# A change to a kernel

A Trainium2 kernel in Tile. Each change is traced through the code before it is run; then its result is given, and at the end why.

## The inputs

From the reference program:

~~~python
D_MODEL = 1024
BATCH = 1
SEQ = 2048
DEPTH = 1
D_MIX = D_MODEL
CONV_CH = D_MIX // 2
CONV_WIDTH = 31
FOX_HEADS = 8
FOX_HEAD_DIM = 64
FOX_WIDTH = FOX_HEADS * FOX_HEAD_DIM
Q_BLOCK = 128
N_MEM = 256
MEM_HEADS = 4
MEM_HEAD_DIM = 128
MEM_INNER = MEM_HEADS * MEM_HEAD_DIM
D_FF = 4 * D_MODEL
EPS = 1e-6
NEG_INF = -1e30
IN_COLS = 2 * CONV_CH + 3 * FOX_WIDTH + FOX_HEADS
kernel_name = "hymba_conformer_fox_sandwich_memory"
_drawn_inputs = setup_inputs
def setup_inputs(seed: int = 0) -> dict:
    key = jax.random.key(seed)
    ks = jax.random.split(key, 24)
    nrm = lambda k, shape, fan_in: jax.random.normal(k, shape, jnp.float32) * (fan_in ** -0.5)
    gain = lambda k, shape: 1.0 + 0.05 * jax.random.normal(k, shape, jnp.float32)
    small = lambda k, shape: 0.02 * jax.random.normal(k, shape, jnp.float32)
    L = DEPTH
    return {
        "x": jax.random.normal(ks[0], (BATCH, SEQ, D_MODEL), jnp.float32),
        "mem": jax.random.normal(ks[1], (BATCH, N_MEM, D_MODEL), jnp.float32),
        "norm_mix_pre": gain(ks[2], (L, D_MODEL)),
        "norm_mix_post": gain(ks[3], (L, D_MODEL)),
        "w_in": nrm(ks[4], (L, D_MODEL, IN_COLS), D_MODEL),
        "b_forget": jax.random.uniform(ks[5], (L, FOX_HEADS), jnp.float32, 1.0, 5.0),
        "conv_w": nrm(ks[6], (L, CONV_WIDTH, CONV_CH), CONV_WIDTH),
        "conv_b": small(ks[7], (L, CONV_CH)),
        "conv_ln_g": gain(ks[8], (L, CONV_CH)),
        "conv_ln_b": small(ks[9], (L, CONV_CH)),
        "w_out": nrm(ks[10], (L, D_MIX, D_MODEL), D_MIX),
        "norm_mem_pre": gain(ks[11], (L, D_MODEL)),
        "norm_mem_post": gain(ks[12], (L, D_MODEL)),
        "norm_memkv": gain(ks[13], (L, D_MODEL)),
        "w_mq": nrm(ks[14], (L, D_MODEL, MEM_INNER), D_MODEL),
        "w_mk": nrm(ks[15], (L, D_MODEL, MEM_INNER), D_MODEL),
        "w_mv": nrm(ks[16], (L, D_MODEL, MEM_INNER), D_MODEL),
        "w_mo": nrm(ks[17], (L, MEM_INNER, D_MODEL), MEM_INNER),
        "norm_mlp_pre": gain(ks[18], (L, D_MODEL)),
        "norm_mlp_post": gain(ks[19], (L, D_MODEL)),
        "w_up": nrm(ks[20], (L, D_MODEL, D_FF), D_MODEL),
        "w_down": nrm(ks[21], (L, D_FF, D_MODEL), D_FF),
    }
def setup_inputs(seed=0):
    import zlib
    import numpy as np
    out = dict(_drawn_inputs(seed))
    spreads = {}
    factors = {'conv_ln_b': 4.148}
    for name, (base, spread) in spreads.items():
        noise = np.random.default_rng([zlib.crc32(name.encode()), seed]).standard_normal(out[name].shape)
        drawn = base * np.exp(spread * noise) if base else spread * noise
        out[name] = __import__('jax').numpy.asarray(drawn.astype(out[name].dtype))
    for name, factor in factors.items():
        out[name] = (out[name] * factor).astype(out[name].dtype)
    return out
~~~

## The kernel

This version passes the check below. Parts that the changes do not touch are left out, as marked.

~~~python
from contextlib import ExitStack, contextmanager
import numpy as np
import concourse.bass as bass
import concourse.tile as tile
from concourse import mybir
from concourse._compat import with_exitstack
from concourse.masks import make_identity
F32 = mybir.dt.float32
F32R = mybir.dt.float32r
AF = mybir.ActivationFunctionType
ALU = mybir.AluOpType
AX = mybir.AxisListType
PSUM = bass.MemoryType.PSUM
DRAM = bass.MemoryType.DRAM
P = 128
S = 2048
D = 1024
KT = D // P
TC = 512
NCH = S // TC
HALF = 1024
NH = 8
DH = 64
CONV = 31
PAD = CONV - 1
CCH = 512
NMEM = 256
MH = 4
DFF = 4096
EPS = 1e-6
NEG = -1e30
# ... lines 32 to 46 stand in the diff
    pinned = False
    def __init__(self, tc, engine):
        self.tc, self.engine = tc, engine
    def __getattr__(self, name):
        op = getattr(self.engine, name)
        def issue(*args, **kw):
            ins = op(*args, **kw)
            if Engine.pinned:
                self.tc.keep_in_program_order(ins)
            return ins
        return issue
class Trunk:
    def __init__(self, ctx, tc, ins, out):
# ... lines 60 to 67 left out
        self.sb = pool("sb")
        self.pp = pool("ps", space=PSUM)
        self.dr = pool("dr", space=DRAM)
    def _t(self, pool, shape, dt, tag, bufs, name):
        self.n += 1
        return pool.tile(shape, dt, name=f"{name}_{self.n}", tag=tag, bufs=bufs)
    def tile(self, tag, shape, dt=F32, name="t"):
        return self._t(self.sb, shape, dt, tag, BUFS[tag], name)
    def ps(self, tag, shape=(P, TC)):
        return self._t(self.pp, list(shape), F32, tag, BUFS[tag], tag)
    def st(self, shape, dt=F32, name="st"):
        return self._t(self.sb, shape, dt, "st", 12, name)
    def dram(self, shape, dt=F32, name="d"):
        self.n += 1
        return self.dr.tile(shape, dt, name=f"{name}_{self.n}", tag=f"{name}_{self.n}")
# ... lines 83 to 88 left out
    def load(self, dst, src):
        self.nc.gpsimd.dma_start(dst, src)
    def store(self, dst, src):
        self.nc.sync.dma_start(dst, src)
    def add(self, out, a, b):
        self.v.tensor_tensor(out=out, in0=a, in1=b, op=ALU.add)
    def mul(self, out, a, b):
        self.v.tensor_tensor(out=out, in0=a, in1=b, op=ALU.mult)
    def split(self, hi, lo, x):
        self.a.copy(hi, x)
        self.v.tensor_tensor(out=lo, in0=x, in1=hi.bitcast(F32), op=ALU.subtract)
    def scaled_split(self, hi, lo, x, s):
        self.a.activation(hi, x, AF.Copy, scale=s)
        self.v.scalar_tensor_tensor(
            out=lo, in0=x, scalar=s, in1=hi.bitcast(F32), op0=ALU.mult, op1=ALU.subtract)
    def weight(self, src, shape, into=None, g=MAIN):
        with self.ahead(SCHED["hw"]):
            raw = self.tile("wr", [P] + shape, F32, "wr")
            self.nc.sync.dma_start(raw, src)
            if into is None:
# ... lines 109 to 111 left out
            self.split(hi, lo, raw)
        return hi, lo
    def wtiles(self, src, g=MAIN):
        wh, wl = self.weight(src, [KT, P], g=g)
        return [(wh[:, k], wl[:, k]) for k in range(KT)]
    def mm3(self, ps, lhs, rhs, first=True, last=True):
        mm = self.nc.tensor.matmul
        n = len(lhs)
        for j, ((ah, al), (bh, bl)) in enumerate(zip(lhs, rhs)):
            mm(ps, ah, bh, start=first and j == 0, stop=False)
            mm(ps, ah, bl, start=False, stop=False)
            mm(ps, al, bh, start=False, stop=last and j == n - 1)
    def square_sum(self, ss, x, first, tag):
# ... lines 125 to 129 left out
        self.add(ss, ss, sq)
    def token_mean(self, ss, mean):
        n = ss.shape[1] // P
        ps = self.ps("stat")
# ... lines 134 to 136 left out
    def token_rstd(self, ss, mean):
        n = ss.shape[1] // P
        r = self.st([P, 4], name="rstd")[:, :n]
        self.a.activation(r, self.token_mean(ss, mean), AF.Sqrt, bias=self.eps, scale=1.0)
        self.v.reciprocal(r, r)
        return r
    def spread(self, r):
        n = r.shape[1]
        ps = self.ps("stat")
        for t in range(n):
            self.nc.tensor.matmul(ps[:, t * P : (t + 1) * P], r[:, t : t + 1].to_broadcast([P, P]), self.ident,
# ... lines 148 to 156 left out
    def setup(self):
        nc, i = self.nc, self.i
        ct = lambda shape, name, dt=F32: self.cpool.tile(shape, dt, name=name)
        self.ident = ct([P, P], "ident")
        make_identity(nc, self.ident)
        self.ones = ct([P, 1], "ones")
        self.v.memset(self.ones, 1.0)
        self.mean_d, self.mean_c = ct([P, 1], "mean_d"), ct([P, 1], "mean_c")
        self.v.memset(self.mean_d, 1.0 / D)
        self.v.memset(self.mean_c, 1.0 / CCH)
        self.eps = ct([P, 1], "eps")
        self.v.memset(self.eps, EPS)
        self.a.activation(self.st([P, 1], name="warm"), self.eps, AF.Sqrt)
        self.g = ct([P, 7, KT], "gains")
        self.cw = ct([P, 4, CONV], "convw")
        self.cvec = ct([P, 3, 4], "cvec")
# ... lines 173 to 186 stand in the diff
        self.d_x1 = [self.dram([P, KT, TC], name="dx1") for _ in range(NCH)]
        self.d_x2 = [self.dram([P, KT, TC], name="dx2") for _ in range(NCH)]
    def setup_late(self):
        nc, i = self.nc, self.i
        self.load(self.cw, i["conv_w"])
        self.load(self.cvec, i["cvec"])
        self.load(self.bf, i["b_forget"])
        z = self.tile("vs", [P, PAD], name="zpad")
# ... lines 195 to 200 stand in the diff
        yield 1
        self.a.copy(self.wf[:, :, 0:NH], raw)
        self.v.tensor_tensor(out=self.wf[:, :, 32 : 32 + NH], in0=raw,
                                in1=self.wf[:, :, 0:NH].bitcast(F32), op=ALU.subtract)
    def mem_load(self):
        m = self.tile("bk", [P, KT, NMEM], name="mem")
        self.load(m, self.i["mem"].rearrange("k p t -> p k t"))
        return m[:, :4], m[:, 4:]
    def x_load(self, c, dma, tag, parts=2):
        xs = [self.tile(tag, [P, 4, TC], name="x") for _ in range(2)]
        n = KT // parts
        for k in range(0, KT, n):
            dma(xs[k // 4][:, k % 4 : k % 4 + n],
                self.i["x"][k : k + n, :, c * TC : (c + 1) * TC].rearrange("k p t -> p k t"))
        return xs
    def normed(self, xs, g, w, stag, out=None, tags=None):
        ss = self.tile(stag, [P, w], name="nss")
        for k in range(KT):
            self.square_sum(ss, xs[k // 4][:, k % 4], k == 0, stag)
# ... lines 220 to 224 left out
        sp = self.halves(out, xs, w, tags) if tags else iter(())
        for k in range(KT):
            x = xs[k // 4][:, k % 4]
            self.v.scalar_tensor_tensor(out=x, in0=x, scalar=g[:, k : k + 1], in1=r,
                                        op0=ALU.mult, op1=ALU.mult)
            if k % 2:
                if k > 1:
                    next(sp, None)
                yield 1.2
        for _ in sp:
            pass
    def halves(self, out, xs, w, tags):
        hl = self.pair8(w, "h", tags)
        out.extend(self.ktiles(hl))
        for k in range(0, KT, 2):
            sl = slice(k % 4, k % 4 + 2)
            self.split(hl[0][k // 4][:, sl], hl[1][k // 4][:, sl], xs[k // 4][:, sl])
            yield 1.2
    def memory(self):
# ... lines 244 to 246 left out
        yield from self.normed(m, self.g[:, 3], NMEM, "bs", mt, ["bu", "bp"] * 2)
        mk = self.tile("bk", [P, MH, 2, NMEM], F32R, name="mk")
        for h in range(MH):
            w = self.wtiles(i["w_mk"][h], SIDE)
            ps = self.ps("pt")
            self.mm3(ps[:, :NMEM], w, mt)
            self.split(mk[:, h, 0], mk[:, h, 1], ps[:, :NMEM])
            yield 2.6
        self.store(self.d_mk, mk.bitcast(F32))
        mv = self.tile("bk", [P, 2, 2, MH * P], F32R, name="mv")
        pss = [self.ps("sc") for _ in range(2)]
        for q in range(4):
            wh, wl = self.weight(i["w_mv"][q], [2, MH * P], g=SIDE)
            for t in range(2):
                sl = slice(t * P, (t + 1) * P)
                self.mm3(pss[t], [(a[:, sl], b[:, sl]) for a, b in mt[2 * q : 2 * q + 2]],
                         [(wh[:, k], wl[:, k]) for k in range(2)], first=q == 0, last=q == 3)
            yield 2.6
        for t in range(2):
            self.split(mv[:, t, 0], mv[:, t, 1], pss[t])
        self.store(self.d_mv, mv.bitcast(F32))
        yield 1
    def mix_in(self, h, ht, late, after):
        nc, i = self.nc, self.i
        for t in range(4):
            glu, key, query = self.glu(h, t, ht), self.qk(h, t, ht, 12), self.qk(h, t, ht, 8)
            if t == 0:
                for _ in range(4):
                    yield next(glu)
                next(late, None)
                yield next(key)
                for _ in late:
                    pass
                yield next(key)
            yield from glu
            yield from key
            yield from query
            if t == 0:
                yield from self.gate(h, ht)
        for b in range(2):
            wv = []
            for q in range(2):
                wv.append([self.tile("mu", [P, 4, 256], F32R, name="wv") for _ in range(2)])
                self.weight(i["w_v"][b, q], [4, 256], wv[q])
            wk = [(wv[k // 4][0][:, k % 4], wv[k // 4][1][:, k % 4]) for k in range(KT)]
            for t in range(8):
                sl = slice((t % 4) * P, (t % 4 + 1) * P)
                ps = self.ps("mm")
                self.mm3(ps[:, :256], [(a[:, sl], bb[:, sl]) for a, bb in ht[t // 4]], wk)
                v = self.tile("ms", [P, 4, 2, DH], F32R, name="v")
                pv = ps[:, :256].rearrange("p (h d) -> p h d", d=DH)
                self.split(v[:, :, 0], v[:, :, 1], pv)
                self.store(
                    self.d_v[h][4 * b : 4 * b + 4, :, t].rearrange("h p d -> p h d"),
                    v.bitcast(F32).rearrange("p h l d -> p h (l d)"))
                yield 2.6
                if b == 1 and t == 3:
                    for _ in after:
                        pass
    def glu(self, h, t, ht):
# ... lines 307 to 311 left out
        for j in range(2):
            ps = self.ps("mm")
            self.mm3(ps, wg, ht[j])
            sig = self.tile("ms", [P, TC], name="sig")
            self.a.activation(sig, ps, AF.Sigmoid)
            yield 5.2
            ps = self.ps("mm")
            self.mm3(ps, wa, ht[j])
            self.mul(sig, ps, sig)
            c = 2 * h + j
            self.store(self.d_u[t][:, PAD + c * TC : PAD + (c + 1) * TC], sig)
            yield 5.2
        self.conv_push(2 * h, t)
        for k in range(4 if t == 3 else 0):
            self.conv_push(2 * h + 1, k)
    def qk(self, h, t, ht, base):
        w = self.wtiles(self.i["w_in"][base + t], SIDE if t == 0 and base == 12 else MAIN)
        for j in range(2):
            ps = self.ps("mm")
            self.mm3(ps, w, ht[j])
            yield 5.1
            o = self.tile("mu", [P, 2, TC], F32R, name="qk")
# ... lines 334 to 340 stand in the diff
        box = {}
        def tap(w):
            cw = self.cw[:, t, w : w + 1]
            if w == 0:
                box["u"] = u = self.tile("vs", [P, PAD + TC], name="cu")
                self.load(u, self.d_u[t][:, c * TC : (c + 1) * TC + PAD])
                box["a"] = a = self.tile("vs", [P, TC], name="acc")
                self.v.tensor_scalar(out=a, in0=u[:, :TC], scalar1=cw, scalar2=self.cvec[:, 0, t : t + 1],
                                     op0=ALU.mult, op1=ALU.add)
            else:
                a = box["a"]
                ins = self.v.scalar_tensor_tensor(out=a, in0=box["u"][:, w : w + TC], scalar=cw, in1=a,
                                                  op0=ALU.mult, op1=ALU.add)
                self.tc.keep_in_program_order(ins)
            if w == CONV - 1:
                self.store(self.d_cu[c][:, t], a)
        for w in range(CONV):
            self.bg.append((c, 0.66, lambda w=w: tap(w)))
    def conv_norm(self, a, tag):
        tot = self.tile(tag, [P, TC], name="tot")
        self.add(tot, a[:, 0], a[:, 1])
        self.add(tot, tot, a[:, 2])
        self.add(tot, tot, a[:, 3])
        yield SCHED["y4"]
        mu = self.ps("stat")
        self.nc.tensor.matmul(mu, self.ones[:, 0:1].to_broadcast([P, P]), tot, start=True, stop=True)
        ss = self.tile(tag, [P, TC], name="lss")
        for t in range(4):
            self.v.scalar_tensor_tensor(out=a[:, t], in0=mu, scalar=-1.0 / CCH, in1=a[:, t],
                                        op0=ALU.mult, op1=ALU.add)
# ... lines 371 to 375 left out
        for t in range(4):
            self.mul(a[:, t], a[:, t], r)
            self.a.activation(a[:, t], a[:, t], AF.Silu, bias=self.cvec[:, 2, t : t + 1],
                              scale=self.cvec[:, 1, t : t + 1])
            yield SCHED["y4"]
    def gate(self, h, ht):
        nc = self.nc
        W = HALF
        z, e, u, ln = [self.tile("mu", [NH, W], name="gate") for _ in range(4)]
        for j in range(2):
            ps = self.ps("mm")
            for k in range(KT):
                xh, xl = ht[j][k]
                nc.tensor.matmul(ps[: 32 + NH], self.wf[:, k], xh, start=k == 0, stop=False)
                nc.tensor.matmul(ps[: 32 + NH], self.wf[:, k], xl, start=False, stop=k == KT - 1)
            sl = slice(j * TC, (j + 1) * TC)
            self.a.copy(e[:, sl], ps[32 : 32 + NH])
            self.v.scalar_tensor_tensor(
                out=z[:, sl], in0=ps[:NH], scalar=self.bf, in1=e[:, sl], op0=ALU.add, op1=ALU.add)
            yield 3.5
        self.a.activation(e, z, AF.Abs)
        self.a.activation(e, e, AF.Exp, scale=-1.0)
        self.v.tensor_scalar(out=u, in0=e, scalar1=1.0, scalar2=None, op0=ALU.add)
        self.v.scalar_tensor_tensor(out=e, in0=u, scalar=-1.0, in1=e, op0=ALU.add, op1=ALU.subtract)
        self.a.activation(ln, u, AF.Ln)
        self.v.reciprocal(u, u)
        self.mul(e, e, u)
        self.v.tensor_tensor(out=ln, in0=ln, in1=e, op=ALU.subtract)
        self.v.tensor_scalar(out=z, in0=z, scalar1=0.0, scalar2=None, op0=ALU.min)
        self.v.tensor_tensor(out=ln, in0=ln, in1=z, op=ALU.subtract)
        self.v.tensor_tensor_scan(
            out=u, data0=self.ones[:NH, 0:1].to_broadcast([NH, W]), data1=ln,
# ... lines 408 to 452 stand in the diff
        nc.tensor.transpose(ps[:32, :P], flat, self.ident)
# ... lines 454 to 539 stand in the diff
        yield 1.5
# ... lines 541 to 572 stand in the diff
            ps = self.ps(g["ps"])
            self.mm3(ps, w, kt)
            self.take_y(ps, ys, f, self.g[:, 1], ss, g["s"])
            yield 5.2
        xs = self.x_load(c, self.load, g["k"])
        yield from self.residual(ys, ss, xs, self.d_x1[c])
# ... lines 579 to 585 stand in the diff
        sc = self.token_rstd(s2, self.mean_d)
        self.v.tensor_scalar(out=sc, in0=sc, scalar1=float(P) ** -0.5, scalar2=None, op0=ALU.mult)
        yield from self.cross(c, h2, sc, g)
# ... lines 589 to 600 stand in the diff
        mv = self.tile(g["k"], [P, 2, 2, MH * P], F32R, name="mv2")
        self.load(mv, self.d_mv)
        o2 = [self.tile(g["k"], [P, 2, 2, TC], F32R, name="mo") for _ in range(2)]
        os = []
# ... lines 605 to 618 stand in the diff
                    self.v.scalar_tensor_tensor(out=mx, in0=mx, scalar=-1.0, in1=sc[:, 2 * a : 2 * a + 2],
                                                   op0=ALU.mult, op1=ALU.mult)
                    for b in range(2):
                        t = 2 * a + b
                        self.a.activation(p[:, t], ps[:, b * NMEM : (b + 1) * NMEM], AF.Exp,
                                             bias=mx[:, b : b + 1], scale=sc[:, t : t + 1],
                                             accum_out=rsum[:, t : t + 1])
                    yield 0.7
                self.v.reciprocal(rsum, rsum)
                for t in range(4):
                    self.v.tensor_scalar(out=p[:, t], in0=p[:, t], scalar1=rsum[:, t : t + 1], scalar2=None,
                                            op0=ALU.mult)
                yield 0.7
            if pend is not None:
                pp, ph = pend
                pts = []
                for m in range(2):
                    ps = self.ps(g["tp"])
                    for t in range(4):
                        nc.tensor.transpose(ps[:, t * P : (t + 1) * P], pp[:, t, m * P : (m + 1) * P], self.ident)
                    pt = self.tile(g["u2"], [P, 2, TC], F32R, name="mpt")
                    self.split(pt[:, 0], pt[:, 1], ps)
                    pts.append((pt[:, 0], pt[:, 1]))
                    yield 0.6
                ps = self.ps(g["pv"])
                dsl = slice(ph * P, (ph + 1) * P)
                self.mm3(ps, [(mv[:, m, 0, dsl], mv[:, m, 1, dsl]) for m in range(2)], pts)
                o = o2[ph // 2][:, ph % 2]
                self.split(o[:, 0], o[:, 1], ps)
                os.append((o[:, 0], o[:, 1]))
# ... lines 649 to 655 stand in the diff
            self.load(xs[b], self.d_x1[c][:, 4 * b : 4 * b + 4])
        for f2 in range(4):
            wh, wl = self.weight(i["w_mo"][f2], [2, MH, P], g=g)
            for e in range(2):
                f = 2 * f2 + e
                ps = self.ps(g["ps"])
                self.mm3(ps, [(wh[:, e, k], wl[:, e, k]) for k in range(MH)], os)
# ... lines 663 to 669 stand in the diff
        hl = self.pair8(TC, "h3", ["mk"] * 4)
        ss = self.tile("ms", [P, TC], name="ss3")
        for k in range(KT):
            x = xs[k // 4][:, k % 4]
            self.scaled_split(hl[0][k // 4][:, k % 4], hl[1][k // 4][:, k % 4], x, self.g[:, 5, k : k + 1])
            self.square_sum(ss, x, k == 0, "ms")
            yield 1.3
        r4 = self.tile("row", [P, 4], name="r2")
        self.v.tensor_scalar(out=r4, in0=self.token_mean(ss, self.mean_d), scalar1=EPS, scalar2=None, op0=ALU.add)
        self.v.reciprocal(r4, r4)
        self.h3[c] = (self.ktiles(hl), r4)
        self.kept = self.x2.pop(c)
    def mlp(self, c, before=(), ahead=()):
        nc, i = self.nc, self.i
        before, ahead = iter(before), iter(ahead)
        ht, r4 = self.h3.pop(c)
        ys = [self.tile("mk", [P, 4, TC], name="yacc") for _ in range(2)]
        ssy = r2 = None
        def up(f):
            hid = self.tile("mu", [P, 2, TC], F32R, name="hid")
            w = self.wtiles(i["w_up"][f])
            ps = self.ps("mm")
            self.mm3(ps, w, ht)
            r = self.tile("ms", [P, TC], name="relu")
            self.a.activation(r, ps, AF.Relu)
            self.a.activation(r, r, AF.Square)
            self.split(hid[:, 0], hid[:, 1], r)
# ... lines 697 to 699 left out
        for f in range(5):
            hids.append(up(f))
            next(before, None)
            next(before, None)
            yield 5.2
        for _ in before:
            pass
        for blk in range(nb):
            cur, hids = hids[:4], hids[4:]
            if blk == nb - 1 and c == NCH - 1:
                yield from self.finale(c, cur, ys, r4)
                return
            if blk == nb - 1:
                r2 = self.tile("ms", [P, TC], name="r2b")
                self.a.copy(r2, self.spread(r4))
                ssy = self.tile("ms", [P, TC], name="ssy")
            for o2 in range(4):
                wh, wl = self.weight(i["w_down"][blk, o2], [2, 4, P])
                for e in range(2):
                    o = 2 * o2 + e
                    ps = self.ps("mm")
                    self.mm3(ps, [(wh[:, e, k], wl[:, e, k]) for k in range(4)], cur)
                    y = ys[o // 4][:, o % 4]
                    if blk == 0:
                        self.a.copy(y, ps)
                    else:
                        self.add(y, ps, y)
                    if blk == nb - 1:
                        self.mul(y, y, r2)
                        self.square_sum(ssy, y, o == 0, "ms")
                if blk == nb - 1:
                    for _ in range(3):
                        next(ahead, None)
                yield 5.2
            for f in range(4 * blk + 5, min(4 * blk + 9, DFF // P)):
                hids.append(up(f))
                yield 5.2
        for _ in ahead:
            pass
        self.fin[c] = (ys, ssy)
    def finale(self, c, cur, ys, r4):
        ws = []
        for o2 in range(4):
            w = self.tile("bk", [P, 2, 2, 4, P], F32R, name="wlast")
            ws.append(self.weight(self.i["w_down"][DFF // 512 - 1, o2], [2, 4, P], (w[:, 0], w[:, 1])))
        r2 = self.tile("ms", [P, TC], name="r2b")
        self.a.copy(r2, self.spread(r4))
        def out(sl, ssy):
            r = self.spread(self.token_rstd(ssy, self.mean_d))
            yield
            for f in range(KT):
                y = ys[f // 4][:, f % 4, sl]
                self.v.scalar_tensor_tensor(out=y, in0=y, scalar=self.g[:, 6, f : f + 1], in1=r,
                                            op0=ALU.mult, op1=ALU.mult)
                self.add(y, y, self.kept[f // 4][:, f % 4, sl])
                if f % 2:
                    dst = self.out[f - 1 : f + 1, :, c * TC + sl.start : c * TC + sl.stop]
                    self.store(dst.rearrange("k p t -> p k t"), ys[f // 4][:, f % 4 - 1 : f % 4 + 1, sl])
                yield
        prior = iter(())
        for b in range(TC // QB):
            sl = slice(b * QB, (b + 1) * QB)
            ssy = self.tile("ms", [P, QB], name="ssy")
            for o in range(KT):
                wh, wl = ws[o // 2]
                ps = self.ps("mm")[:, :QB]
                self.mm3(ps, [(wh[:, o % 2, k], wl[:, o % 2, k]) for k in range(4)],
                         [(h[:, sl], l[:, sl]) for h, l in cur])
                y = ys[o // 4][:, o % 4, sl]
                self.add(y, ps, y)
                self.mul(y, y, r2[:, sl])
                self.square_sum(ssy, y, o == 0, "ms")
                next(prior, None)
                yield 2.6
            for _ in prior:
                pass
            prior = out(sl, ssy)
        for _ in prior:
            pass
    def mlp_out(self, c):
        nc = self.nc
        ys, ssy = self.fin.pop(c)
        r = self.spread(self.token_rstd(ssy, self.mean_d))
        yield 1
        xs = []
        def fetch(f):
            xs.append(self.tile("ms", [P, TC], name="x2r"))
            self.load(xs[f], self.d_x2[c][:, f])
        fetch(0)
        for f in range(KT):
            if f + 1 < KT:
                fetch(f + 1)
            y = ys[f // 4][:, f % 4]
            self.v.scalar_tensor_tensor(out=y, in0=y, scalar=self.g[:, 6, f : f + 1], in1=r,
                                           op0=ALU.mult, op1=ALU.mult)
            self.add(y, y, xs[f])
            if f % 2:
                self.store(self.out[f - 1 : f + 1, :, c * TC : (c + 1) * TC].rearrange("k p t -> p k t"),
                           ys[f // 4][:, f % 4 - 1 : f % 4 + 1])
# ... lines 799 to 803 left out
    def background(self, t):
        while self.bg and self.tb < t:
            _, cost, fn = self.bg.pop(0)
            self.tb += cost
            with self.ahead(-SCHED["hb"]):
                fn()
    def steps(self, gen, ahead):
        gen = iter(gen)
        while True:
            p = self.tc.cur_priority
            self.tc.cur_priority = p - int(ahead)
            c = next(gen, 0)
# ... lines 816 to 819 left out
    def drive(self, main, side=(), ratio=1.0, bg=0.0, drain=True):
# ... lines 821 to 824 left out
        for c in main:
            tm += c
            while ts < tm * ratio:
                s = next(side, 0)
                if s is None:
# ... lines 830 to 834 left out
        for s in side if drain else ():
            if s is None:
# ... lines 837 to 839 left out
    def run(self):
# ... lines 841 to 843 left out
        self.h3, self.x2, self.fin = {}, {}, {}
        xs = self.x_load(0, nc.sync.dma_start, "mk", 4)
        nc.sync.dma_start(self.g, self.i["gains"])
        h = [[] for _ in range(NCH)]
        tags = ["mk"] * 4, ["mk", "mk", "bk", "bk"]
        n0 = self.normed(xs, self.g[:, 0], TC, "ms", h[0], tags[0])
        xs = [xs] + [None] * 3
        def norm(c, *to):
            xs[c] = self.x_load(c, nc.sync.dma_start if c == 1 else self.load, "bk")
            yield 1
            yield from self.normed(xs[c], self.g[:, 0], TC, "ms" if c == 1 else "bs", *to)
        def side():
            yield from self.memory()
            yield from norm(2)
            yield from norm(3)
        def halves(c):
            yield from self.halves(h[c], xs[c], TC, tags[c % 2])
        Engine.pinned = True
        late = self.setup_late()
        next(late)
        next(n0)
        n1 = norm(1, h[1], tags[1])
        m0 = self.mix_in(0, h[:2], n1, halves(2))
        next(m0)
        next(n0)
        next(n0)
        next(n0)
        next(m0)
        next(n1)
        self.drive(n0)
        self.drive(late)
        next(n1)
        for _ in range(4):
            next(m0)
# ... lines 878 to 880 left out
        def tail():
            for c in range(NCH):
                yield from self.attend(c)
                while self.x2:
                    yield None
                self.conv_flush(c)
                yield from self.mix_out(c, FIRST if c == 0 else SIDE)
                done.add(c)
        side = tail()
        def prep(c):
            while c not in done:
                next(side, None)
            yield from self.mlp_prep(c)
# ... lines 894 to 905 left out
def _layout(a):
# ... lines 907 to 912 left out
    L = {}
# ... lines 914 to 933 left out
def kernel(**inputs):
# ... lines 935 to 938 left out
    for name, a in _layout(inputs).items():
        arrays[f"in_{name}_dram"] = a
        args.append(nc.dram_tensor(f"in_{name}_dram", a.shape, mybir.dt.from_np(a.dtype), kind="ExternalInput").ap())
    args.append(nc.dram_tensor("out_0_dram", (KT, P, S), F32, kind="ExternalOutput").ap())
# ... lines 943 to 947 left out
~~~

## The check

Each version is built for the chip and then run in the instruction-level simulator with its race detector on. The run must end, and the outputs must be finite and agree with the reference within bounds. A version can fail by a data race, a semaphore race, a deadlock, NaN or inf, wrong values, a read of memory that it has not written, or a refusal by the build. The simulator fills memory that was never written with NaN and refuses most reads of bytes that still belong to an earlier tile. Tile gives a tile its slot at its first write; tiles of one tag take their slots in the order in which the code first writes them, while other ready work may be reordered; a deadlock over slots is found when the kernel is built.

## Change 1, to the kernel above

~~~diff
--- before.py
+++ after.py
@@ -32,15 +32,15 @@
 QB = 256
 BUFS = {
     "wr": 2, "wh": 2, "wl": 2, "xh": 1, "xl": 1,
-    "mk": 6, "bk": 7, "vk": 1,
+    "mk": 6, "bk": 7,
     "mu": 5, "bu": 2, "bp": 2,
-    "ms": 4, "bs": 3, "vs": 4,
+    "ms": 4, "bs": 3, "bq": 2, "ba": 2, "vs": 3,
     "row": 2,
     "mm": 2, "sc": 2, "pt": 2, "o": 1, "stat": 1,
 }
 MAIN = dict(k="mk", u="mu", u2="mu", s="ms", ps="mm", tp="mm", pv="mm", w=("wh", "wl"))
 SIDE = dict(k="bk", u="bu", u2="bp", s="bs", ps="sc", tp="pt", pv="o", w=("xh", "xl"))
-FIRST = dict(SIDE, rb="vk", y1="vk", q1="vk")
+FIRST = dict(SIDE, rb="bu", y1="bp", q1=("bq", "ba"))
 SCHED = dict(hw=135, hb=117, hs=62.8, hm=39.2, r0=0.243, a0=0.35, a1=1.16, b1=0.186, m0=0.85, m1=0.986, m2=1.12,
            bm=0.161, y1=3.05, y2=2.3, y3=2.97, y4=1.95)
 class Engine:
@@ -173,14 +173,19 @@
         self.bf = ct([NH, 1], "bf")
         self.wf = ct([P, KT, 32 + NH], "wf", F32R)
         self.carry = ct([NH, 1], "carry")
+        self.mask = ct([P, TC], "mask")
+        nc.gpsimd.memset(self.mask, 0.0)
+        nc.gpsimd.affine_select(out=self.mask[:, TC - P :], in_=self.mask[:, TC - P :], pattern=[[-1, P]],
+                                compare_op=ALU.is_ge, fill=NEG, base=0, channel_multiplier=1)
         self.rs = {c: ct([P, NH, 4], f"rs{c}") for c in range(NCH)}
         self.d_u = [self.dram([P, PAD + S], name="du") for _ in range(4)]
         self.d_cu = [self.dram([P, 4, TC], name="dcu") for _ in range(NCH)]
         self.d_att = [self.dram([4, P, TC], name="datt") for _ in range(NCH)]
         self.d_k = [[self.dram([2, 2, DH, HALF], name="dk") for _ in range(2)] for _ in range(4)]
-        self.d_q = [[self.dram([2, 2, DH, TC], name="dq") for _ in range(NCH)] for _ in range(4)]
+        self.d_q = [[self.dram([2, 2, DH + 2, TC], name="dq") for _ in range(NCH)] for _ in range(4)]
+        self.d_kx = [self.dram([NH, 3, HALF], name="dkx") for _ in range(2)]
+        self.d_m = [[self.dram([4, P], name="dm") for _ in range(NH)] for _ in range(NCH)]
         self.d_v = [self.dram([NH, P, 8, P], name="dv") for _ in range(2)]
-        self.d_nc = [self.dram([NH, HALF], name="dnc") for _ in range(2)]
         self.d_rs = [self.dram([NH, TC], name="drs") for _ in range(NCH)]
         self.d_mk = self.dram([P, MH, 2, NMEM], name="dmk")
         self.d_mv = self.dram([P, 2, 2, MH * P], name="dmv")
@@ -195,6 +200,14 @@
         self.v.memset(z, 0.0)
         for t in range(4):
             self.store(self.d_u[t][:, :PAD], z)
+        one = self.tile("mu", [NH, 2 * TC], name="one")
+        self.v.memset(one, 1.0)
+        for h in range(2):
+            self.load(self.d_kx[h][:, 2], one[:, :HALF])
+        for t in range(4):
+            for c in range(NCH):
+                self.load(self.d_q[t][c][:, :, DH:].rearrange("e l o t -> (e l) o t"),
+                          one[:4].rearrange("p (o t) -> p o t", o=2))
         self.v.memset(self.wf.bitcast(F32), 0.0)
         raw = self.tile("vs", [P, KT, NH], name="wfraw")
         self.load(raw, i["w_f"])
@@ -334,7 +347,7 @@
             self.scaled_split(o[:, 0], o[:, 1], ps, 1.0 if base == 12 else DH ** -0.5)
             for e in range(2):
                 dst = (self.d_k[t][h][e, :, :, j * TC : (j + 1) * TC] if base == 12
-                       else self.d_q[t][2 * h + j][e])
+                       else self.d_q[t][2 * h + j][e, :, :DH])
                 self.store(dst.rearrange("l d t -> d l t"), o[e * DH : (e + 1) * DH].bitcast(F32))
             yield 0.1
     def conv_push(self, c, t):
@@ -408,45 +421,30 @@
             initial=0.0 if h == 0 else self.carry, op0=ALU.mult, op1=ALU.add)
         if h == 0:
             self.a.copy(self.carry, u[:, W - 1 : W])
-        self.store(self.d_nc[h], u)
+        self.split(e.bitcast(F32R), z.bitcast(F32R), u)
+        self.store(self.d_kx[h][:, 0], e)
+        self.store(self.d_kx[h][:, 1], z)
     def attend(self, c):
         nc = self.nc
-        L = TC * (c + 1)
-        small = L <= HALF
-        pend = None
+        peaks, sums = [], []
         for hd in range(NH):
-            t, e = hd // 2, hd % 2
-            if small:
-                kv = self.tile("bk", [P, 2, L], F32R, name="kv")
-                ks, v = kv[:, 0], kv[:, 1].rearrange("p (t d) -> p t d", d=P)
-            else:
-                ks = self.tile("bk", [P, L], F32R, name="ks")
-                v = self.tile("bk", [P, L // P, P], F32R, name="vv")
-            bias = self.tile("vk" if hd % 2 else "bk", [P, L], name="bias")
-            for g in range((L + HALF - 1) // HALF):
-                w = min(HALF, L - g * HALF)
-                sl = slice(g * HALF, g * HALF + w)
-                self.load(ks[:, sl], self.d_k[t][g][e, :, :, :w].rearrange("l d t -> (l d) t"))
-                self.load(bias[:, sl], self.d_nc[g][hd : hd + 1, :w].to_broadcast([P, w]))
-                self.load(v[:, 8 * g : 8 * g + w // P], self.d_v[g][hd, :, : w // P])
-            q = self.tile("bu", [P, 2, TC], F32R, name="q")
-            for r in range(2):
-                self.load(q[r * DH : (r + 1) * DH], self.d_q[t][c][e].rearrange("l d t -> d l t"))
-            for b in range(TC // QB):
-                rows = []
-                sc = self.scores(c, hd, b, ks, bias, q, small, rows)
-                pv = self.values(*pend) if pend is not None else iter(())
-                for cost in sc:
-                    yield cost
-                    cost = next(sc, None)
-                    if cost is not None:
-                        yield cost
-                    cost = next(pv, None)
-                    if cost is not None:
-                        yield cost
-                yield from pv
-                pend = (c, hd, b, rows, v)
-        yield from self.values(*pend)
+            T = {}
+            peaks.append(self.peaks(c, hd, T))
+            sums.append(self.values(c, hd, T))
+        n = 4 * (c + 1)
+        def chain(gens):
+            for g in gens:
+                yield from g
+        p1, p2 = chain(peaks), chain(sums)
+        for _ in range(n + 4):
+            cost = next(p1, None)
+            if cost is not None:
+                yield cost
+        for cost in p2:
+            yield cost
+            cost = next(p1, None)
+            if cost is not None:
+                yield cost
         flat = self.rs[c].rearrange("p a b -> p (a b)")
         self.v.reciprocal(flat, flat)
         ps = self.ps("stat")
@@ -454,86 +452,101 @@
         rt = self.tile("bs", [32, P], name="rt")
         self.a.copy(rt, ps[:32, :P])
         self.store(self.d_rs[c].rearrange("a (b c) -> (a b) c", c=P), rt)
-    def scores(self, c, hd, b, ks, bias, q, small, rows):
+    def halves_of(self, L):
+        for g in range((L + HALF - 1) // HALF):
+            w = min(HALF, L - g * HALF)
+            yield g, w, slice(g * HALF, g * HALF + w)
+    def peaks(self, c, hd, T):
         nc = self.nc
-        L = c * TC + (b + 1) * QB
-        dg = self.tile("bs", [P, 2, P], name="dg")
-        nc.gpsimd.affine_select(
-            out=dg, in_=bias[:, L - QB : L].rearrange("p (t k) -> p t k", k=P), pattern=[[0, 2], [-1, P]],
-            compare_op=ALU.is_ge, fill=NEG, base=0, channel_multiplier=1)
-        if small:
-            pr = self.tile("bk", [P, 2, HALF], name="prow")
-            rows += [pr[:, 0, :L], pr[:, 1, :L]]
-        else:
-            rows += [self.tile("bk", [P, L], name="prow") for _ in range(2)]
-        mx = self.st([P, 2, 8], name="mx")
-        for t in range(2):
-            Lt = L - (1 - t) * P
-            p = rows[t][:, :Lt]
-            qs = slice(b * QB + t * P, b * QB + (t + 1) * P)
-            n = 0
-            for k0 in range(0, Lt, TC):
+        t, e = hd // 2, hd % 2
+        L = TC * (c + 1)
+        T["kb"] = kb = self.tile("bk", [P, L], F32R, name="kb")
+        for g, w, sl in self.halves_of(L):
+            self.load(kb[:DH, sl], self.d_k[t][g][e, 0, :, :w])
+            self.load(kb[DH : DH + 3, sl], self.d_kx[g][hd, :, :w])
+        q1 = self.tile("bq", [P, TC], F32R, name="q1")
+        self.load(q1[: DH + 2], self.d_q[t][c][e, 0])
+        mx = self.st([P, 4, 4], name="mx")
+        for t4 in range(4):
+            Lt = c * TC + (t4 + 1) * P
+            for n, k0 in enumerate(range(0, Lt, TC)):
                 w = min(TC, Lt - k0)
                 ps = self.ps("sc")
-                nc.tensor.matmul(ps[:, :w], q[:, 0, qs], ks[:, k0 : k0 + w], start=True, stop=False)
-                nc.tensor.matmul(ps[:, :w], q[:, 1, qs], ks[:, k0 : k0 + w], start=False, stop=True)
-                d0 = max(Lt - P, k0)
-                parts = []
-                if min(d0, k0 + w) > k0:
-                    parts.append((k0, min(d0, k0 + w), bias[:, k0 : min(d0, k0 + w)]))
+                nc.tensor.matmul(ps[:, :w], q1[: DH + 2, t4 * P : (t4 + 1) * P], kb[: DH + 2, k0 : k0 + w],
+                                 start=True, stop=True)
                 if k0 + w == Lt:
-                    parts.append((d0, Lt, dg[:, t]))
-                for (a, z, bi) in parts:
                     self.v.tensor_tensor_reduce(
-                        out=p[:, a:z], in0=ps[:, a - k0 : z - k0], in1=bi, op0=ALU.add, op1=ALU.max,
-                        scale=1.0, scalar=-3e38, accum_out=mx[:, t, n : n + 1])
-                    n += 1
-                if k0 + w == Lt:
-                    nm = mx[:, t, 7:8]
-                    self.v.tensor_reduce(nm, mx[:, t, :n], axis=AX.X, op=ALU.max, negate=True)
-                    self.a.activation(p, p, AF.Exp, bias=nm, scale=1.0,
-                                         accum_out=self.rs[c][:, hd, 2 * b + t : 2 * b + t + 1])
-                yield 0.43 * w / TC
-    def values(self, c, hd, b, prow, v):
+                        out=ps[:, :w], in0=ps[:, :w], in1=self.mask[:, TC - w :], op0=ALU.add, op1=ALU.max,
+                        scale=1.0, scalar=-3e38, accum_out=mx[:, t4, n : n + 1])
+                else:
+                    self.v.tensor_reduce(mx[:, t4, n : n + 1], ps, axis=AX.X, op=ALU.max)
+                yield 0.23 * w / TC
+            if t4 == 1:
+                T["ka"] = ka = self.tile("bk", [P, L], F32R, name="ka")
+                T["v"] = v = self.tile("bk", [P, L // P, P], F32R, name="vv")
+                T["q"] = q = self.tile("bu", [P, 2, TC], F32R, name="q")
+                for g, w, sl in self.halves_of(L):
+                    self.load(ka[:, sl], self.d_k[t][g][e, :, :, :w].rearrange("l d t -> (l d) t"))
+                    self.load(v[:, 8 * g : 8 * g + w // P], self.d_v[g][hd, :, : w // P])
+                for r in range(2):
+                    self.load(q[r * DH : (r + 1) * DH, 0], self.d_q[t][c][e, 0, :DH])
+                self.load(q[: DH + 2, 1], self.d_q[t][c][e, 1])
+        nm = self.st([P, 4], name="nm")
+        self.v.tensor_reduce(nm, mx[:, :, : c + 1], axis=AX.X, op=ALU.max, negate=True)
+        ps = self.ps("stat")
+        nc.tensor.transpose(ps[:4, :P], nm, self.ident)
+        mr = self.tile("row", [4, P], F32R, name="mr")
+        self.a.copy(mr, ps[:4, :P])
+        self.store(self.d_m[c][hd], mr.bitcast(F32))
+        self.load(T["q"][DH + 2 : DH + 3, 1], self.d_m[c][hd].rearrange("a b -> (a b)")[None])
+    def values(self, c, hd, T):
         nc = self.nc
-        L = c * TC + (b + 1) * QB
         e = hd % 2
-        nk = L // P
-        o = self.ps("o")[:, :QB]
+        ka, kb, v, q = T["ka"], T["kb"], T["v"], T["q"]
+        nk = 4 * (c + 1)
+        o = self.ps("o")
+        acc = None
         prev = None
-        for k0 in range(0, nk + 2, 2):
+        for j in range(nk + 1):
             cur = None
-            if k0 < nk:
-                pt, at = self.ps("pt"), 0
-                for k in range(2):
-                    for t in range(1 if k0 + k == nk - 1 else 0, 2):
-                        nc.tensor.transpose(
-                            pt[:, at : at + P], prow[t][:, (k0 + k) * P : (k0 + k + 1) * P], self.ident)
-                        at += P
+            if j < nk:
+                q0 = max(j - 4 * c, 0) * P
+                js = slice(j * P, (j + 1) * P)
+                ps = self.ps("pt")
+                nc.tensor.matmul(ps[:, q0:], ka[:, js], q[:, 0, q0:], start=True, stop=False)
+                nc.tensor.matmul(ps[:, q0:], kb[: DH + 3, js], q[: DH + 3, 1, q0:], start=False, stop=True)
+                p = self.tile("ba" if j == 0 else "bs", [P, TC], name="p")
+                self.a.activation(p[:, q0:], ps[:, q0:], AF.Exp)
+                if j >= 4 * c:
+                    dg = p[:, q0 : q0 + P]
+                    nc.gpsimd.affine_select(out=dg, in_=dg, pattern=[[1, P]], compare_op=ALU.is_ge, fill=0.0,
+                                            base=0, channel_multiplier=-1)
                 pp = self.tile("bp", [P, 2, TC], F32R, name="pp")
-                self.split(pp[:, 0, :at], pp[:, 1, :at], pt[:, :at])
-                cur = (k0, pp)
+                self.split(pp[:, 0, q0:], pp[:, 1, q0:], p[:, q0:])
+                if j == 0:
+                    acc = p
+                else:
+                    nc.gpsimd.tensor_tensor(out=acc[:, q0:], in0=acc[:, q0:], in1=p[:, q0:], op=ALU.add)
+                cur = (j, q0, pp)
             if prev is not None:
-                g, pp = prev
-                order = [(0, 0), (0, 1), (1, 0), (1, 1)]
-                if g == nk - 2:
-                    order = [(0, 0), (1, 0), (1, 1), (0, 1)] if g == 0 else order[2:] + order[:2]
-                for n, (k, l) in enumerate(order):
-                    if g + k == nk - 1:
-                        out, rhs = o[:, P:], pp[:, l, QB : QB + P]
-                    else:
-                        out, rhs = o, pp[:, l, k * QB : (k + 1) * QB]
-                    nc.tensor.matmul(out, v[:, g + k], rhs, start=g == 0 and n == 0, stop=g == nk - 2 and n == 3)
+                k, z, pp = prev
+                for l in range(2):
+                    nc.tensor.matmul(o[:, z:], v[:, k], pp[:, l, z:], start=k == 0 and l == 0,
+                                     stop=k == nk - 1 and l == 1)
             prev = cur
-            if k0 % 4 == 0 or k0 >= nk:
-                yield 1.74 if 0 < k0 < nk else 0.87
-        tmp = self.tile("bs", [P, QB], name="otmp")
+            if j < nk:
+                yield 0.9 * (TC - q0) / TC
+        ps = self.ps("stat")
+        for t in range(4):
+            nc.tensor.matmul(ps[:, t : t + 1], acc[:, t * P : (t + 1) * P], self.ones, start=True, stop=True)
+        self.a.copy(self.rs[c][:, hd], ps[:, :4])
+        tmp = self.tile("bs", [P, TC], name="otmp")
         mine, other = slice(e * DH, (e + 1) * DH), slice((1 - e) * DH, (2 - e) * DH)
         self.a.copy(tmp[mine], o[other])
         self.add(tmp[mine], o[mine], tmp[mine])
-        self.store(self.d_att[c][hd // 2, mine, b * QB : (b + 1) * QB], tmp[mine])
+        self.store(self.d_att[c][hd // 2, mine], tmp[mine])
     def take_y(self, ps, ys, f, g, ss, tag):
-        self.a.activation(ys[f // 4][:, f % 4], ps, AF.Copy, scale=g[:, f : f + 1])
+        self.a.activation(ys[f // 2][:, f % 2], ps, AF.Copy, scale=g[:, f : f + 1])
         self.square_sum(ss, ps, f == 0, tag)
     def residual(self, ys, ss, xs, dst):
         r = self.token_rstd(ss, self.mean_d)
@@ -541,32 +554,40 @@
         r = self.spread(r)
         yield 1
         for k in range(KT):
-            y = ys[k // 4][:, k % 4]
+            y = ys[k // 2][:, k % 2]
             self.mul(y, y, r)
             self.add(y, y, xs[k // 4][:, k % 4])
-            if k % 4 == 3:
-                self.store(dst[:, k - 3 : k + 1], ys[k // 4])
+            if k % 2:
+                self.store(dst[:, k - 1 : k + 1], ys[k // 2])
             yield SCHED["y1"]
+    def pairs(self, g, role, name):
+        if role in g and role != "k":
+            return [self.tile(g[role], [P, 2, TC], name=name) for _ in range(2)]
+        y = self.tile(g["k"], [P, 4, TC], name=name)
+        return [y[:, 0:2], y[:, 2:4]]
     def mix_out(self, c, g):
         nc, i = self.nc, self.i
         cu = self.tile(g["k"], [P, 4, TC], name="cu")
         self.load(cu, self.d_cu[c])
         at = self.tile(g["k"], [P, 4, TC], name="at")
         self.load(at, self.d_att[c].rearrange("t p n -> p t n"))
-        rb = self.tile(g.get("rb", g["k"]), [P, 4, TC], name="rb")
+        rb = self.pairs(g, "rb", "rb")
         for e in range(2):
-            self.load(rb[e * DH : (e + 1) * DH],
-                      self.d_rs[c].rearrange("(t e) n -> e t n", e=2)[e : e + 1].to_broadcast([DH, 4, TC]))
+            for b in range(2):
+                self.load(rb[b][e * DH : (e + 1) * DH],
+                          self.d_rs[c].rearrange("(t e) n -> e t n", e=2)[e : e + 1, 2 * b : 2 * b + 2]
+                          .to_broadcast([DH, 2, TC]))
         yield 1
         yield from self.conv_norm(cu, g["s"])
         hl = self.pair8(TC, "cat", [g["k"]] * 4)
         for b in range(2):
             if b == 1:
-                self.mul(at, at, rb)
+                for k in range(2):
+                    self.mul(at[:, 2 * k : 2 * k + 2], at[:, 2 * k : 2 * k + 2], rb[k])
             self.split(hl[0][b], hl[1][b], (cu, at)[b])
             yield SCHED["y3"]
         kt = self.ktiles(hl)
-        ys = [self.tile(t, [P, 4, TC], name="y") for t in (g["k"], g.get("y1", g["k"]))]
+        ys = self.pairs(g, "k", "y") + self.pairs(g, "y1", "y")
         ss = self.tile(g["s"], [P, TC], name="ss")
         for f in range(KT):
             w = self.wtiles(i["w_out"][f], g)
@@ -579,7 +600,7 @@
         h2 = self.pair8(TC, "h2", [g["k"]] * 4)
         s2 = self.tile(g["s"], [P, TC], name="s2s")
         for k in range(KT):
-            x = ys[k // 4][:, k % 4]
+            x = ys[k // 2][:, k % 2]
             self.scaled_split(h2[0][k // 4][:, k % 4], h2[1][k // 4][:, k % 4], x, self.g[:, 2, k : k + 1])
             self.square_sum(s2, x, k == 0, g["s"])
             yield SCHED["y2"]
@@ -589,12 +610,17 @@
     def cross(self, c, h2, sc, g):
         nc, i = self.nc, self.i
         kt = self.ktiles(h2)
-        q2 = [self.tile(t, [P, 2, 2, TC], F32R, name="mq") for t in (g["k"], g.get("q1", g["k"]))]
+        q2 = []
         for f in range(MH):
+            if f == 2 and "q1" in g:
+                q2 += [[self.tile(t, [P, TC], F32R, name="mq") for t in g["q1"]] for _ in range(2)]
+            elif f % 2 == 0:
+                mq = self.tile(g["k"], [P, 2, 2, TC], F32R, name="mq")
+                q2 += [[mq[:, h, 0], mq[:, h, 1]] for h in range(2)]
             w = self.wtiles(i["w_mq"][f], g)
             ps = self.ps(g["ps"])
             self.mm3(ps, w, kt)
-            self.split(q2[f // 2][:, f % 2, 0], q2[f // 2][:, f % 2, 1], ps)
+            self.split(*q2[f], ps)
             yield 5.2
         mk = self.tile(g["k"], [P, MH, 2, NMEM], F32R, name="mk2")
         self.load(mk, self.d_mk)
@@ -605,14 +631,14 @@
         pend = None
         for hd in range(MH + 1):
             if hd < MH:
-                q = q2[hd // 2][:, hd % 2]
+                qh, ql = q2[hd]
                 p = self.tile(g["u"], [P, 4, NMEM], name="mp")
                 rsum = self.st([P, 4], name="rsum")
                 for a in range(2):
                     ps = self.ps(g["ps"])
                     for b in range(2):
                         qsl = slice((2 * a + b) * P, (2 * a + b + 1) * P)
-                        self.mm3(ps[:, b * NMEM : (b + 1) * NMEM], [(q[:, 0, qsl], q[:, 1, qsl])],
+                        self.mm3(ps[:, b * NMEM : (b + 1) * NMEM], [(qh[:, qsl], ql[:, qsl])],
                                  [(mk[:, hd, 0], mk[:, hd, 1])])
                     mx = self.st([P, 2], name="mmx")
                     self.v.tensor_reduce(mx, ps.rearrange("p (b m) -> p b m", b=2), axis=AX.X, op=ALU.max)
@@ -649,7 +675,8 @@
                 yield 1.5
             if hd < MH:
                 pend = (p, hd)
-        ys = [self.tile(t, [P, 4, TC], name="y2") for t in (g["k"], g.get("y1", g["k"]))]
+        y2 = [self.tile(g["k"], [P, 4, TC], name="y2") for _ in range(2)]
+        ys = [y[:, 2 * b : 2 * b + 2] for y in y2 for b in range(2)]
         ss = self.tile(g["s"], [P, TC], name="ss2")
         xs = [self.tile(g["k"], [P, 4, TC], name="x1") for _ in range(2)]
         for b in range(2):
@@ -663,7 +690,7 @@
                 self.take_y(ps, ys, f, self.g[:, 4], ss, g["s"])
                 yield 2.6
         yield from self.residual(ys, ss, xs, self.d_x2[c])
-        self.x2[c] = ys
+        self.x2[c] = y2
     def mlp_prep(self, c):
         nc = self.nc
         xs = self.x2[c]
~~~

### Trace

1. The hunks, in diff order.
- BUFS drops `vk`, adds `bq` 2 and `ba` 2, and takes `vs` from 4 to 3. FIRST is retagged.
- `setup` adds `mask`, `d_kx` and `d_m`, and widens `d_q` to DH+2 rows. `d_nc` goes.
- `setup_late` writes ones to `d_kx` row 2 and `d_q` rows 64 and 65.
- `qk` stores rows `:DH`; `gate` stores a hi/lo split.
- `attend` becomes `peaks` plus `values`, on bk, bq, ba, bs, bp, bu, row, st and PSUM sc, pt, o, stat.
- `take_y`, `residual`, `mix_out` and `cross` use two-plane views. `x2[c]` becomes `y2`.

2. Space per partition. `vk` frees 8192 bytes and one `vs` slot about 2168. Four 2048-byte slots and `mask` add 10240. `mr` widens `row` to 512 bytes, two slots. The sum rises by less than 1 KiB. mx stays at 64 bytes. `one` is [8,1024], 4096 bytes, equal to a `mu` slot. No growth of note.

3. Who writes the extended rows? `one[:4]` viewed as [4,2,512] matches `d_q[...][:, :, DH:]` as (e l)=4, o=2, t=512. `d_kx[h][:, 2]` is [8,1024] from `one[:, :HALF]`. Rows 0 and 1 come from `store(self.d_kx[h][:, 0], e)` and `z`, after the last reads of e and z in the gate. `kb[:67]` receives 64 k_hi rows and 3 extra rows. `q1[:66]` and `q[:66, 1]` receive 66 each. Row 66 of `q[:, 1]` comes from `d_m`. Every row read is written. F32 to F32R loads go through gpsimd, the queue that the Trainium skill's DMA page requires for casts.

4. Is the algebra right? `ka` is [k_hi; k_lo] and `q[:,0]` is [q_hi; q_hi]. The second matmul gives k_hi·q_lo + nc_hi + nc_lo − m. The sum is score plus bias minus peak. The peak uses the hi parts only of q and k and is rounded, but one m per query serves both numerator and sum, so it cancels. This holds.

5. Peaks by hand, c=0: t4=0 has Lt=128, w=128, `mask[:, 384:]`, the triangle p−k≥0. At t4=3, w=512, mask is zero up to 384. At c=3 each t4 has 4 chunks, n=0..3, filling `mx[:, t4, :4]`. `mx[:, :, :c+1]` reads only written columns. `tensor_tensor_reduce` has one PSUM input and a 4-byte PSUM output, both legal. nm transposes to [4,128]; flattened, entry 128a+b is query 128a+b. Correct order.

6. Values by hand. For c=0, j=0, q0=0; j=3, q0=384. `affine_select` keeps query−key≥0 with keys on partitions. Can exp overflow before the mask? Future keys add at most 127 gate steps, roughly 50 with bias near 1, below about 88. Finite, then filled with 0. `acc` is j=0's p, whose q0 is always 0, so all 512 columns exist; later adds touch `q0:`. The gpsimd ops touch SBUF only.

7. PSUM flags. `o[:, z:]` has `start` only at k=0, l=0, where z=0, so every column is overwritten once and then added to. The stop matmul covers only columns 384 to 511, while the removed code ordered its last matmul to cover all of `o`. Does that matter? The Trainium skill's PSUM page says `last_mm` has no observable effect on hardware. Row sums use four starts in one bank, each a single matmul; bits are cleared but not data, so four columns stand for `a.copy`.

8. Generator order. `peaks` yields n=4(c+1) times per head, and its tail runs at the next call. Before values(0), n+4 calls are made, so head 0's tail has run and q row 66 is loaded. Values(h) starts after n+4+hn calls, at least (h+1)n+1. T is filled before each lazy body reads it.

9. Slots of `bk`. Head 2's `kb` is first written at p1 call 2n+1, which is loop trip n−3. Alive then: kb0, ka0, v0, kb1, ka1, v1, kb2, exactly 7. `ka2` follows at trip n+2c−1; its load waits for ka0, but no pinned op before the end of values(0) needs it.

10. Could fewer than 7 be free? `while self.x2: yield None` stands after attend, so attend can run with two `y2` tiles held in `bk`, and h[3] may hold two more during mix_in(1). With 5 slots, kb2 needs kb0 and ka0 back. In the code, the DVE reduce of kb2 precedes the DVE splits of j=n−3..n−1. Do the last ka0/kb0 matmuls need those splits? pt has 2 slots released by exp on ACT; `bs` gives 3 slots for the three p tiles; the ACT hi copies of j=n−3 and n−2 find pp slots freed by earlier matmuls. So matmul n−1 can run without the blocked DVE work, kb0 and ka0 come free, and kb2 is loaded. This closes if ACT and DVE are pinned separately and main ACT work in the window does not wait on DVE. The driving lines are left out, so a residue remains.

11. Other tags. bu: q holds two; the third is only loaded, waiting with no pinned reader ahead. bq: two q1. row: `r4` of one chunk is read by `spread(r4)` before the steps on the printed `ahead` iterator, leaving a slot for `mr` if prep runs there. vs 3: u0, a0, u1 fit, and a1 follows u0's last tap.

12. FIRST. rb takes two bu tiles after the q tiles end. y takes two bp tiles, read last by `square_sum` before cross's mpt. q1 makes bq×2 and ba×2, matching the bufs. `y2` now has both tiles on `bk`: mo 2, x1 2, y2 2 makes 6 of 7, one more than before. Tight only if h[3] were still held; the long w_out phase before it makes that unlikely, though the deciding lines are left out.

13. Shapes. `residual` indexes `ys[k // 2][:, k % 2]` and stores 2 planes. `mlp_prep` reads `xs[k // 4][:, k % 4]` from `y2`, two 4-plane tiles. `split(*q2[f], ps)` and `qh[:, qsl]` are two-dimensional. All agree.

14. Forecast weighing. Data flow, shapes, masks and PSUM bits all close. The riskiest new access is the first write of kb two heads ahead under tag `bk`; the line that closes it is `for _ in range(n + 4)`, which limits the lead so that at most seven of attend's tiles are live at that write. A slot deadlock is the remaining possible failure. The expectation is a pass.

Verdict before the run: it passes the check (chance of passing: 66 in 100).

### Result

The version deadlocked.

~~~text
DeadlockException: Deadlock detected!
Tile acc_911_5488 (needed by I-5489, InstTensorScalarPtr from kernel.py::53) is waiting for a slot of tag 'vs' of pool 'sb' (bufs=3); all of that tag's slots are held by acc_785_4648, cu_784_4646, cu_910_5486.
Tile q1_981_5842 (needed by I-5843, InstDMACopy from kernel.py::90) is waiting for a slot of tag 'bq' of pool 'sb' (bufs=2); all of that tag's slots are held by q1_921_5623, q1_938_5669.
Tile q_1006_5946 (needed by I-5949, InstDMACopy from kernel.py::90) is waiting for a slot of tag 'bu' of pool 'sb' (bufs=2); all of that tag's slots are held by q_929_5640, q_958_5737.
Tile y2_848_5016 (needed by I-5187, InstActivation from kernel.py::53) is waiting for a slot of tag 'bk' of pool 'sb' (bufs=7); all of that tag's slots are held by h_511_2916, h_512_2917, mo_797_4699, mo_798_4700, x1_850_5018, x1_851_5019, y2_847_5015.
Tile sc_886_5253 (needed by I-5254, InstMatmult from kernel.py::121) is waiting for a slot of tag 'sc' of pool 'ps' (bufs=2); all of that tag's slots are held by sc_874_5174, sc_876_5191.
Tile wh_1195_6743 (needed by I-6745, InstTensorCopy from kernel.py::53) is waiting for a slot of tag 'wh' of pool 'sb' (bufs=2); all of that tag's slots are held by wh_1131_6487, wh_1170_6639.
Tile wr_1260_6998 (needed by I-6999, InstDMACopy from kernel.py::107) is waiting for a slot of tag 'wr' of pool 'sb' (bufs=2); all of that tag's slots are held by wr_1194_6741, wr_1232_6886.
Tile mm_1083_6287 (needed by I-6288, InstMatmult from kernel.py::121) is waiting for a slot of tag 'mm' of pool 'ps' (bufs=2); all of that tag's slots are held by mm_1039_6093, mm_1066_6206.
If the tiles on a line above must be live at the same time, raise bufs= for their tag or give some of them another tag.
  line 970, in kernel: with tile.TileContext(nc) as tc:
~~~

## Trying a fix

Step 12 found it: `h_511`, `h_512`, two `mo`, two `x1` and `y2_847` fill `bk`'s 7, so `y2_848` waits. `x1` can follow the last product. Then `attend(1)` needs more than the three slots beside `h` and `y2`, so it must wait for `x2`.

~~~diff
--- before.py
+++ after.py
@@ -679,7 +679,4 @@
         ys = [y[:, 2 * b : 2 * b + 2] for y in y2 for b in range(2)]
         ss = self.tile(g["s"], [P, TC], name="ss2")
-        xs = [self.tile(g["k"], [P, 4, TC], name="x1") for _ in range(2)]
-        for b in range(2):
-            self.load(xs[b], self.d_x1[c][:, 4 * b : 4 * b + 4])
         for f2 in range(4):
             wh, wl = self.weight(i["w_mo"][f2], [2, MH, P], g=g)
@@ -690,4 +687,7 @@
                 self.take_y(ps, ys, f, self.g[:, 4], ss, g["s"])
                 yield 2.6
+        xs = [self.tile(g["k"], [P, 4, TC], name="x1") for _ in range(2)]
+        for b in range(2):
+            self.load(xs[b], self.d_x1[c][:, 4 * b : 4 * b + 4])
         yield from self.residual(ys, ss, xs, self.d_x2[c])
         self.x2[c] = y2
@@ -908,7 +908,7 @@
         def tail():
             for c in range(NCH):
-                yield from self.attend(c)
                 while self.x2:
                     yield None
+                yield from self.attend(c)
                 self.conv_flush(c)
                 yield from self.mix_out(c, FIRST if c == 0 else SIDE)
~~~

At `y2` the `bk` count becomes 2 `h`, 2 `mo` and 2 `y2`, six of 7; the second `x1` takes a slot that `mo` leaves. `attend(1)` then finds five slots, as `attend(0)` likely did. No space is added. The remaining risk is the left-out driving code: how it treats an earlier `None`, and whether pinned main work falls into the five-slot window. A pass is more likely than not. Chance of passing: 68 in 100.

The patched version passed the check.

The run confirms that the three hunks together close the stop; it was in the simulator, not on a chip. No run had the moved `x1` load without the moved wait, so the need for the second is unproven: the three slots for `attend(1)` rest on a guess at left-out driving lines. The patch cures the fault and gives up the overlap of `attend(c + 1)` with a waiting `x2[c]`. Another place to mend may be the tag of the second `y2` tile.

## Why change 1 failed

A tile takes its slot at its first write, and a cycle over slots stops the build; both come from the text of the check and the message. Before the change `g.get("y1", g["k"])` gave the second `y2` tile `vk` under FIRST, which kept the same moment at 2 + 2 + 2 + 1 = 7.

The wait closes into a cycle because `take_y` first writes the second tile at f = 4, while the matmuls of f = 6 and 7 still have to read `mo`. Those need `sc` slots, and both are held by earlier products, which only the blocked `take_y` and the one after it drain. `x1` is read only in `residual`, after f = 7. The `h` pair comes from `["mk", "mk", "bk", "bk"]`, likely chunk 3, and the main projections likely still read it. They need `mm` slots, and both are held; the work that drains them likely waits behind the blocked `y2_848`. The other tags in the message are likely downstream waits.

On a chip. The build stops while the instructions are being ordered, so no program exists and nothing reaches a chip.

The trace in hindsight. Step 12 went wrong. It counted "mo 2, x1 2, y2 2 makes 6 of 7, one more than before", named h[3], and called the case "Tight only if h[3] were still held". With the pair that h[3] keeps in `bk` the count is 8, which is over the limit and not tight. It then assumed, without checking, that "the long w_out phase before it makes that unlikely". A duration frees no slot; only the last reader of h does.

The printed code pointed the other way. `tags` sends two h tiles of each odd chunk to `bk`, and step 10 itself allowed them to be live beside the side work. FIRST existed to take work off `bk`. The change kept replacements for `rb`, `y1` and `q1`, but dropped the `y1` lookup for `y2` alone.

Step 14 put the main risk on `kb` two heads ahead, the case that step 9 had counted. The message names no kb, ka or vv tile in `bk`, so that risk did not cause this stop. The patched version also moves the wait on `x2` ahead of `attend`, so its pass does not show whether that risk was real beside a waiting `x2[0]`.

To carry over. When a change removes a tag that relieved a full one, recount the full tag at each former user of the removed tag, and include tiles of the work interleaved with it. A count above `bufs` closes only on the last access that frees a slot, never on how long a phase lasts.
